# A change to a kernel

A Trainium2 kernel in raw Bass. Each change is traced through the code before it is run; then its result is given, and at the end why.

## The inputs

From the reference program:

~~~python
D_MODEL = 2048
BATCH = 1
SEQ = 256
DEPTH = 2
CHUNK = 64
N_MIXERS = 2
N_A = (DEPTH + N_MIXERS - 1) // N_MIXERS
N_B = DEPTH // N_MIXERS
NORM_EPS = 1e-6
SGU_BLOCK = 128
SGU_WIDTH = 2 * D_MODEL
SGU_GROUPS = 16
SGU_GROUP_DIM = SGU_WIDTH // SGU_GROUPS
MLA_HEADS = 16
Q_LORA_RANK = 448
KV_LORA_RANK = 512
QK_NOPE_DIM = 128
QK_ROPE_DIM = 64
V_HEAD_DIM = 128
MLA_WIDTH = MLA_HEADS * V_HEAD_DIM
ROPE_THETA = 10000.0
Q_BLOCK = 128
DEPTH_2 = 1
HG_HEADS = 8
HG_KDIM = 128
HG_VDIM = 128
HG_QF = HG_HEADS * HG_KDIM
HG_WIDTH = HG_HEADS * HG_VDIM
HG_CHUNK = 64
AT_HEADS = 16
AT_KV_HEADS = 2
AT_HEAD_DIM = 64
AT_GROUP = AT_HEADS // AT_KV_HEADS
AT_WIDTH = AT_HEADS * AT_HEAD_DIM
AT_KV_WIDTH = AT_KV_HEADS * AT_HEAD_DIM
WINDOW = 128
BLOCK = 128
D_FF = 4 * D_MODEL
EPS = 1e-6
SPLIT_SIZES = (HG_QF, HG_QF, HG_WIDTH, HG_WIDTH, AT_WIDTH, AT_KV_WIDTH, AT_KV_WIDTH, D_MODEL, D_MODEL)
D_IN = sum(SPLIT_SIZES)
_drawn_inputs = setup_inputs
def setup_inputs(seed=0):
    out = dict(first_inputs(seed))
    for name, value in second_inputs(seed + 1).items():
        if name != "x":
            out[name + "_2"] = value
    return out
def setup_inputs(seed=0):
    import zlib
    import numpy as np
    out = dict(_drawn_inputs(seed))
    spreads = {}
    factors = {'ada_b': 2.765,
     'sgu_norm_g': 5.411,
     'sgu_b_s': 4.506,
     'mla_q_norm_g': 7.779,
     'mla_kv_norm_g': 3.465,
     'q_norm_2': 3.831,
     'k_norm_2': 5.216,
     'sinks_2': 27.317}
    for name, (base, spread) in spreads.items():
        noise = np.random.default_rng([zlib.crc32(name.encode()), seed]).standard_normal(out[name].shape)
        drawn = base * np.exp(spread * noise) if base else spread * noise
        out[name] = __import__('jax').numpy.asarray(drawn.astype(out[name].dtype))
    for name, factor in factors.items():
        out[name] = (out[name] * factor).astype(out[name].dtype)
    return out
~~~

## The kernel

This version passes the check below. Parts that the changes do not touch are left out, as marked.

~~~python
from contextlib import ExitStack, contextmanager
import concourse.bass as bass
import numpy as np
from concourse import mybir
ALU = mybir.AluOpType
ACT = mybir.ActivationFunctionType
F32 = mybir.dt.float32
F32R = mybir.dt.float32r
BF16 = mybir.dt.bfloat16
U32 = mybir.dt.uint32
AX = mybir.AxisListType.X
P = 128
T = 2
S = 256
D = 2048
KT = D // P
W2 = 4096
NB = 512
EPS = 1e-6
RAWS = 4
CHUNKS = 4
CW = 1024
AHEAD = 3
# ... lines 24 to 50 left out
    def __init__(self, base=0):
        self.base, self.each, self.turn = base, 0, None
# ... lines 53 to 55 left out
class Counts:
    def __init__(self):
        self.by = {k: Count() for k in ("raw", "chunk", "acc", "stg", "tg", "ada", "nrm", "dv", "ac", "po", "head", "swa", "hg", "sq", "kept", "bsq", "sums")}
        self.raw, self.chunk, self.acc, self.stg, self.tg, self.ada, self.nrm, self.dv, self.ac, self.po, self.head, self.swa, self.hg, self.sq, self.kept, self.bsq, self.sums = self.by.values()
@contextmanager
def turns(eng, n, n_turns, **each):
# ... lines 62 to 66 left out
    wrong = {k: c.base - start[k] for k, c in n.by.items() if c.base - start[k] != c.each and not (k == "raw" and c.base == start[k])}
    assert not wrong, wrong
    for k, c in n.by.items():
        c.turn, c.base = None, start[k] + n_turns * c.each
ADA_HEAD = 8
PHASES, PHASE_W, PHASE_A = 4, 12, 8
FIRST = PHASES * PHASE_W
MIXED, HEADS_W = 128, 137
PARTIAL = 2 * 3 * PHASE_W
STAGED = PARTIAL + 2 * 59
BEFORE_FFN = STAGED - 8 * 8
SPATIAL = (0, 4, 1, 5, 2, 6, 3, 7)
HEADS = 16
HEADS_C = 2 * HEADS_W
def slot_chunks(h):
    group_ends = h % 4 == 3
    q = [("q", h + 1)]
    if h == HEADS - 1:
        return [("z", 2 * h + 1)]
    if group_ends:
        g = h // 4 + 1
        return [("k", 2 * g), ("k", 2 * g + 1)] + q + [("z", 2 * h + 1), ("v", 2 * g), ("v", 2 * g + 1), ("z", 2 * h + 2)]
    return q + [("z", 2 * h + 1), ("z", 2 * h + 2)]
def head_chunks():
    chunks = [("k", 0), ("k", 1), ("v", 0), ("v", 1), ("q", 0), ("z", 0)]
    for h in range(HEADS):
        chunks += slot_chunks(h)
    return chunks
# ... lines 95 to 100 stand in the diff
    g = chunk // 2
    if g < FIRST:
        j = g % PHASE_W
        return ADA_HEAD + g // PHASE_W * (PHASE_W + PHASE_A) + j + min(j, PHASE_A)
    return ADA_HEAD + PHASES * PHASE_A + g + (min(g, MIXED) - FIRST) // 2 + min(max(g - HEADS_W, 0), 32) // 2 + (g == MIXED - 1)
def build(nc, d, out):
    ctx = ExitStack()
    with ctx:
        def sb(name, shape, dt=F32):
            return ctx.enter_context(nc.sbuf_tensor(name, shape, dt))
        def sem(name):
            return ctx.enter_context(nc.semaphore(name))
        cst = sb("cst", [P, C_END])
        va, vb = sb("va", [P, A_ROWS]), sb("vb", [P, B_ROWS])
        mod = sb("mod", [P, 2, 48])
        cond = sb("cond", [P, KT])
        hscale = sb("hscale", [P, KT])
        gpost = sb("gpost", [P, KT])
        ones = sb("ones", [P, 1])
        rows = sb("rows", [P, 272])
# ... lines 121 to 127 stand in the diff
        a_hi = ctx.enter_context(nc.sbuf_tensor("a_hi", [P, KT, S], F32R, align_bytes=2 * CW))
        a_lo = ctx.enter_context(nc.sbuf_tensor("a_lo", [P, KT, S], F32R, align_bytes=2 * CW))
        hi = ctx.enter_context(nc.sbuf_tensor("hi", [P, CHUNKS, CW], F32R, align_bytes=2 * CW))
        lo = ctx.enter_context(nc.sbuf_tensor("lo", [P, CHUNKS, CW], F32R, align_bytes=2 * CW))
        x = sb("x", [P, T, D])
        v = sb("v", [P, T, W2])
        y = sb("y", [P, T, D])
        raw = sb("raw", [P, RAWS, 2 * CW])
        stage = sb("stage", [P, T, NB])
        tf = sb("tf", [P, 2, NB])
        acc, acc_s, acc_b = sb("acc", [P, NB]), sb("acc_s", [P, NB]), sb("acc_b", [P, NB])
        with nc.sbuf_tensor("ws", [P, 16, P], F32) as ws, nc.sbuf_tensor("wt", [P, 16, P], F32) as wt, \
                nc.sbuf_tensor("gain", [P, W2], F32) as gain:
            xt = gain[:, :].rearrange("p (k s) -> p k s", k=KT)
        with ExitStack() as over:
            def ov(name, shape):
                return over.enter_context(nc.sbuf_tensor(name, shape, F32))
            qt_all = ov("qt_all", [P, 8, S])
            kt_all = ov("kt_all", [P, 2, S])
            v_at = ov("v_at", [P, T, P])
            qt_cur = ov("qt_cur", [P, S])
            swa_s = ov("swa_s", [P, 384])
            swa_pt = ov("swa_pt", [P, 384])
            h_qf = ov("h_qf", [P, 2, T, P])
            h_k, h_g, h_v, h_gate = (ov(k, [P, T, P]) for k in ("h_k", "h_g", "h_v", "h_gate"))
            h_junk = over.enter_context(nc.sbuf_tensor("h_junk", [P, T, P], BF16))
# ... lines 154 to 160 left out
        b_hi = ctx.enter_context(nc.sbuf_tensor("b_hi", [P, KT, S], F32R, align_bytes=2 * CW))
        b_lo = ctx.enter_context(nc.sbuf_tensor("b_lo", [P, KT, S], F32R, align_bytes=2 * CW))
# ... lines 163 to 165 left out
        grow = v[:, 0, 0:D]
# ... lines 167 to 181 left out
        landed = [sem(f"raw_landed{k}") for k in range(RAWS)]
        raw_free, hi_ready, lo_ready, chunk_used = (sem(k) for k in ("raw_free", "hi_ready", "lo_ready", "chunk_used"))
# ... lines 184 to 189 left out
        n_ss, n_var, n_sd, n_rstd, n_out = (sem(k) for k in ("n_ss", "n_var", "n_sd", "n_rstd", "n_out"))
# ... lines 191 to 213 left out
        def load(sp, n, *parts):
            k = n.raw.base % RAWS
            sp.wait_ge(raw_free, n.raw.at(1))
            for place, source, adds in parts:
                sp.dma_start(place(raw[:, k, :]), source).then_inc(landed[k], adds)
            n.raw.base += 1
# ... lines 220 to 226 left out
        def sp_pairs(sp, n, w, col, n_turns, k0=0, slabs=4, ada=None):
            per = 8 * slabs // 4 + (4 if ada is not None else 0)
            with turns(sp, n, n_turns, raw=per) as i:
# ... lines 230 to 233 left out
        def _(sp):
# ... lines 235 to 262 left out
            for j, (m, col, k0) in enumerate(((w, 2 * W2, 0), (w, D, 0), (w, 2 * W2 + D, 0), (wo, 0, 0), (wo, 0, 4))):
# ... lines 264 to 282 left out
            def head_parts(kind, i, e):
                if kind == "q":
                    place = lambda c0, c1: lambda s: s[0:112, e * CW:(e + 1) * CW].rearrange("p (k n) -> p k n", k=4)[:, :, c0:c1]
# ... lines 286 to 288 left out
                if kind == "z":
                    k0, col = i % 8 * 2, 1024 + i // 8 * NB
                    return [(lambda s: s[:, e * CW:(e + 1) * CW].rearrange("p (k n) -> p k n", k=2), wk[:, k0:k0 + 2, col:col + NB])]
                col, k0 = i // 2 * 1024, i % 2 * 2
                c0 = 0 if kind == "k" else P
                return [(lambda s, k=k: s[:, e * CW + k * NB:e * CW + (k + 1) * NB].rearrange("p (j n) -> p j n", j=4),
                         ukv[:, k0 + k, col:col + 1024].rearrange("p (j n) -> p j n", n=256)[:, :, c0:c0 + P]) for k in range(2)]
            chunks = head_chunks()
# ... lines 297 to 309 left out
            for half in range(2):
                with turns(sp, n, 4, raw=8) as i:
# ... lines 312 to 315 left out
                    sp_block(sp, n, w, i * NB + (5376 + half * D))
# ... lines 317 to 320 left out
            for c in range(5):
                if c < 4:
                    sp_pairs(sp, n, d["w_up_2"][0], c * D, 2)
# ... lines 324 to 330 left out
        def hi_next(act, n, ahead=AHEAD):
            q = n.chunk.base + ahead
            r = raw_of(q)
            here = LAND * (r // RAWS + 1)
            if n.raw.turn is not None:
                here = n.raw.turn * (LAND // RAWS * n.raw.each) + here
            act.wait_ge(landed[r % RAWS], here)
            act.wait_ge(chunk_used, n.chunk.at(ahead + 1))
            nc.scalar.activation(hi[:, q % CHUNKS, :], raw[:, r % RAWS, q % 2 * CW:(q % 2 + 1) * CW],
                                 ACT.Copy).then_inc(hi_ready, 1)
        def act_steps(act, n, k, last=False):
            for s in range(k):
                if not last or s < k - AHEAD:
                    hi_next(act, n)
                n.chunk.base += 1
        def act_result(act, n, dst, func=ACT.Copy, aset=None, width=NB, normed=False):
            act.wait_ge(chunk_used, n.chunk.at(CHUNKS))
# ... lines 348 to 358 left out
        def mla_out(act, h):
            act.wait_ge(m_pv, 1 + h + 1)
            act.wait_ge(m_rcp, h + 1)
            for t in range(T):
                nc.scalar.activation(v[:, t, D + h * P:D + (h + 1) * P], ps[:, 5, t * P:(t + 1) * P], ACT.Copy,
                                     scale=m_rec[:, t:t + 1]).then_inc(m_out, 1)
        def act_pairs(act, n, n_turns, dst, func=ACT.Copy, raws=8, last=False):
            add = dict(raw=raws, chunk=16, acc=4, stg=0 if dst else 4)
# ... lines 367 to 388 left out
        def act_pairs_squared(act, n, dst, src, raws=8):
            with turns(act, n, 2, raw=raws, chunk=16, acc=4, stg=0 if dst else 4, bsq=4) as i:
# ... lines 391 to 412 left out
        def act_squares(act, n, src, ready=None):
            for t in range(T):
# ... lines 415 to 419 left out
                nc.scalar.activation(junk[:, 0:one.shape[-1]], one, ACT.Square, accum_out=ss[:, t:t + 1]).then_inc(n_ss, 1)
            n.sq.base += 2
        def act_root(act, n):
            act.wait_ge(n_var, n.nrm.base + 1)
            if n.nrm.base:
                act.wait_ge(n_rstd, n.nrm.base)
            nc.scalar.activation(sd[:, :], var[:, :], ACT.Sqrt).then_inc(n_sd, 1)
            n.nrm.base += 1
        def act_split(act, n, groups, dst, w=P, scale=None, modulated=False, fresh=False, bank=4):
            for g in range(groups):
# ... lines 430 to 436 left out
                if g == 0 and not fresh:
                    act.wait_ge(chunk_used, n.chunk.base + CHUNKS)
# ... lines 439 to 445 left out
        def act_tile_root(act, n, t):
            act.wait_ge(n_var, n.nrm.base + 1)
            act.wait_ge(n_rstd, n.nrm.base)
            nc.scalar.activation(sd[:, t:t + 1], var[:, t:t + 1], ACT.Sqrt).then_inc(n_sd, 1)
# ... lines 450 to 481 left out
        def _(act):
# ... lines 483 to 520 left out
            for k in range(1, AHEAD):
# ... lines 522 to 580 left out
            nc.scalar.activation(early[:, :], ones[:, :], ACT.Sqrt)
# ... lines 582 to 589 left out
            act.wait_ge(chunk_used, n.chunk.base + 2 + CHUNKS)
# ... lines 591 to 612 left out
            act_result(act, n, lambda t: v[:, t, D + 448:D + 960])
            act.wait_ge(acc_free, 4 + n.acc.base)
            act_squares(act, n, lambda t: v[:, t, D + 448:D + 960])
# ... lines 616 to 619 left out
            act_result(act, n, lambda t: v[:, t, D:D + 448], width=448)
            act_steps(act, n, 1)
            act.wait_ge(acc_free, 4 + n.acc.base)
            act_squares(act, n, lambda t: v[:, t, D:D + 448])
            act_root(act, n)
            act_steps(act, n, 1)
            def keys_kept():
                act.wait_ge(chunk_used, n.chunk.base + 1 + CHUNKS)
# ... lines 628 to 649 left out
            act.wait_ge(chunk_used, n.chunk.base + CHUNKS)
# ... lines 651 to 697 left out
            nc.scalar.activation(early[:, :], ones[:, :], ACT.Sqrt)
# ... lines 699 to 706 left out
            act.wait_ge(chunk_used, n.chunk.base + 2 + CHUNKS)
# ... lines 708 to 741 left out
            def mixed_turn(half, i, last=False):
# ... lines 743 to 758 left out
                act.wait_ge(chunk_used, n.chunk.at(CHUNKS))
# ... lines 760 to 792 left out
                act_result(act, n, lambda t: v[:, t, bass.ds(i * NB + half * D, NB)], ACT.Sigmoid)
            for half in range(2):
                with turns(act, n, 4 - half, raw=8, chunk=16, acc=4, swa=2, hg=1) as i:
# ... lines 796 to 834 left out
            gained(7)
            act_block_squares(act, n, x, 3)
            act_root(act, n)
            act_steps(act, n, 3)
            act_result(act, n, None, ACT.Relu, normed=True)
            for b in range(3):
                act_steps(act, n, 8)
                act_result(act, n, None, ACT.Relu, normed=True)
            for c in range(3):
                act_blocks_turning(act, n, a_hi, ACT.Relu, normed=True)
                if c < 2:
                    act_pairs(act, n, 2, None)
            act_blocks_turning(act, n, b_hi, ACT.Copy)
            for b in range(4):
                act_steps(act, n, 8, last=(b == 3))
                act_result(act, n, None)
            assert n.stg.base == STAGED
        def lo_next(dve, n, ahead=AHEAD):
            q = n.chunk.base + ahead
            r = raw_of(q)
            dve.wait_ge(hi_ready, n.chunk.at(ahead + 1))
            nc.vector.tensor_tensor(lo[:, q % CHUNKS, :], raw[:, r % RAWS, q % 2 * CW:(q % 2 + 1) * CW],
                                    hi[:, q % CHUNKS, :].bitcast(F32), ALU.subtract).then_inc(lo_ready, 1)
            if q % 2:
                raw_done(dve, n)
        def raw_done(dve, n):
# ... lines 861 to 866 stand in the diff
            dve.wait_ge(dv_step, n.dv.at())
        def ada_sum(dve, n, a, out=acc, chains=(ps[:, 6, :], acc_b[:, :])):
            k = n.raw.base % RAWS
            here = LAND * (n.raw.base // RAWS + 1)
            if n.raw.turn is not None:
                here = n.raw.turn * (LAND // RAWS * n.raw.each) + here
            dve.wait_ge(landed[k], here)
            for j in range(4):
                w, c = raw[:, k, j * NB:(j + 1) * NB], cond[:, 4 * a + j:4 * a + j + 1]
                to = chains[j % 2]
                if a or j >= 2:
                    dve.wait_ge(dv_step, n.dv.at(-1))
                    ins = nc.vector.scalar_tensor_tensor(out=out[:, :] if a == j == 3 else to, in0=w, scalar=c, in1=to, op0=ALU.mult, op1=ALU.add)
                else:
                    if n.sums.base:
                        dve.wait_ge(ada_acc, n.sums.at())
                    ins = nc.vector.tensor_scalar(to, w, c, None, ALU.mult)
                ins.then_inc(dv_step, 1)
                n.dv.base += 1
            if a == 3:
                dve.wait_ge(dv_step, n.dv.at())
                nc.vector.tensor_tensor(out[:, :], chains[0], out[:, :], ALU.add).then_inc(ada_acc, 1)
                n.sums.base += 1
            raw_done(dve, n)
        def ada_keep(dve, n, layer, col, bank=7, at=0):
            dve.wait_ge(ada_summed, n.ada.at(1))
            nc.vector.tensor_copy(mod[:, layer, bass.ds(col, 4)], ps[:, bank, at:at + 4]).then_inc(ada_kept, 1)
            n.ada.base += 1
        def dve_steps(dve, n, k, last=False, ada=False):
            for s in range(k):
                if not last or s < k - AHEAD:
                    lo_next(dve, n)
                if ada and n.chunk.base % 4 == 0:
                    ada_sum(dve, n, n.chunk.base // 4 % 4)
                n.chunk.base += 1
        def dve_root(dve, n, width):
            nc.vector.tensor_scalar(var[:, :], ss[:, :], 1.0 / width, EPS, ALU.mult, ALU.add).then_inc(n_var, 1)
# ... lines 904 to 911 left out
        def blocks_norm(dve, n):
            n.bsq.base += 8
            dve.wait_ge(block_sq, 2 + n.bsq.base)
            then(dve, n, nc.vector.tensor_reduce(ss[:, :], bss[:, :, :], AX, ALU.add))
            dve_root(dve, n, D)
        def dve_split(dve, n, groups, hi_to, lo_to, w=P, scale=None, bank0=4):
            for g in range(groups):
# ... lines 919 to 921 left out
                if scale is None:
                    ins = nc.vector.tensor_tensor(lo_to[0:w, k:k + 2, :], bank.rearrange("p (k s) -> p k s", k=2),
                                                  hi_to[0:w, k:k + 2, :].bitcast(F32), ALU.subtract)
                else:
                    for e in range(2):
                        ins = nc.vector.scalar_tensor_tensor(out=lo_to[0:w, k + e, :], in0=bank[:, e * S:(e + 1) * S], scalar=scale(k + e),
                                                             in1=hi_to[0:w, k + e, :].bitcast(F32), op0=ALU.mult, op1=ALU.subtract)
                ins.then_inc(t_lo, 1)
                n.tg.base += 1
        def dve_split_modulated(dve, n, groups, hi_to, lo_to, scale, shift):
            def rest(g):
                dve.wait_ge(t_hi, g + 1)
                k = 2 * (g - first)
                nc.vector.tensor_tensor(lo_to[:, k:k + 2, :], tf[:, g % 2, :].rearrange("p (k s) -> p k s", k=2),
                                        hi_to[:, k:k + 2, :].bitcast(F32), ALU.subtract).then_inc(t_lo, 1)
            first = n.tg.base
            for g in range(first, first + groups):
# ... lines 939 to 947 left out
                if g > first:
                    rest(g - 1)
            rest(first + groups - 1)
            n.tg.base += groups
        def dve_pairs(dve, n, n_turns, raws=8, stats=None, ada=None):
            add = dict(raw=raws, chunk=16, acc=4, ada=1 if ada else 0, dv=16 if ada else 0, sums=1 if ada else 0)
# ... lines 954 to 959 left out
                if ada:
                    ada_keep(dve, n, ada[0], i * 4 + ada[1])
        def norm_x(dve, n):
            dve_norm(dve, n, D)
            for t in range(T):
                nc.vector.tensor_scalar(y[:, t, :], x[:, t, :], rstd[:, t:t + 1], None, ALU.mult).then_inc(n_out, 1)
        def dve_blocks_turning(dve, n, hi_to, lo_to, ada=None):
            for b in range(4):
                for e in range(2):
                    dve_steps(dve, n, 3, ada=ada is not None)
                    g = 2 * b + e
                    dve_split(dve, n, 1, hi_to[:, 2 * g:2 * g + 2, :], lo_to[:, 2 * g:2 * g + 2, :])
                dve_steps(dve, n, 2, ada=ada is not None)
                n.acc.base += 2
                if ada and b % 2:
                    ada_keep(dve, n, *ada(b // 2))
        def layer_in(dve, n, layer):
            then(dve, n, nc.vector.scalar_tensor_tensor(
                out=hscale[:, :], in0=mod[:, layer, 16:32], scalar=1.0, in1=va[:, A_PRE + 16 * layer:A_PRE + 16 * layer + 16],
                op0=ALU.add, op1=ALU.mult))
            dve_split_modulated(dve, n, 8, a_hi, a_lo, scale=lambda k: hscale[:, k:k + 1], shift=lambda k: mod[:, layer, k:k + 1])
        def layer_out(dve, n, layer):
            blocks_norm(dve, n)
            for t in range(T):
                dve.wait_ge(y_gated, 8 * layer + 5 + t)
                nc.vector.scalar_tensor_tensor(out=x[:, t, :], in0=y[:, t, :], scalar=rstd[:, t:t + 1], in1=x[:, t, :],
# ... lines 986 to 992 stand in the diff
            n.nrm.base += 1
            dve.wait_ge(n_rstd, n.nrm.base)
        def dve_tile_gated(dve, t, s, frees):
            last = slice(D - NB, D)
            nc.vector.tensor_tensor(y[:, t, last], ps[:, 2 * s + t, :], grow[:, last], ALU.mult).then_inc(acc_free, frees)
        def dve_x_update(dve, t, b):
            at = slice(b * NB, (b + 1) * NB)
            nc.vector.scalar_tensor_tensor(out=x[:, t, at], in0=y[:, t, at], scalar=rstd[:, t:t + 1], in1=x[:, t, at],
                                           op0=ALU.mult, op1=ALU.add).then_inc(x_updated, 1)
        def dve_x_normal(dve, t, b):
            at = slice(b * NB, (b + 1) * NB)
            nc.vector.tensor_scalar(y[:, t, at], x[:, t, at], rstd[:, t:t + 1], None, ALU.mult).then_inc(n_out, 1)
        def dve_modulated(dve, n, i, t, p, layer, ahead):
            dve.wait_ge(t_turned, n.tg.base + ahead + 1)
            dve.wait_ge(t_kept, n.kept.base + i)
            for e in range(2):
                k = 2 * p + e
                ins = nc.vector.tensor_scalar(turned_x[:, i % 4, e, :], ps[:, 4 + i % 4, e * P:(e + 1) * P],
                                              hscale[:, k:k + 1], mod[:, layer, k:k + 1], ALU.mult, ALU.add)
            ins.then_inc(t_kept, 1)
        def dve_pair(dve, n, i, t, p, layer):
            dve.wait_ge(t_hi, n.tg.base + 1)
            to = slice(t * P, (t + 1) * P)
            if layer is None:
                for e in range(2):
                    k = 2 * p + e
                    ins = nc.vector.scalar_tensor_tensor(out=a_lo[:, k, to], in0=ps[:, 4 + i % 4, e * P:(e + 1) * P],
                                                         scalar=va[:, A_MIX + k:A_MIX + k + 1], in1=a_hi[:, k, to].bitcast(F32),
                                                         op0=ALU.mult, op1=ALU.subtract)
            else:
                ks = slice(2 * p, 2 * p + 2)
                ins = nc.vector.tensor_tensor(a_lo[:, ks, to], turned_x[:, i % 4, :, :], a_hi[:, ks, to].bitcast(F32), ALU.subtract)
# ... lines 1025 to 1033 left out
        def _(dve):
# ... lines 1035 to 1039 left out
            early = (ps[:, 6, :], ps[:, 5, :])
            ada_sum(dve, n, 0, acc, early)
            n.sq.base += 2
            dve.wait_ge(n_ss, n.sq.base)
            nc.vector.tensor_scalar(var[:, :], ss[:, :], 1.0 / D, EPS, ALU.mult, ALU.add).then_inc(n_var, 1)
            ada_sum(dve, n, 1, acc, early)
# ... lines 1046 to 1048 left out
            ada_sum(dve, n, 2, acc, early)
            ada_sum(dve, n, 3, acc, early)
            for a in range(3):
                ada_sum(dve, n, a, acc_s, early)
            ada_keep(dve, n, 0, 0)
            ada_sum(dve, n, 3, acc_s, early)
# ... lines 1055 to 1061 left out
            def split(p):
                n.kept.base += 2
                for g in range(2 * p, 2 * p + 2):
                    dve.wait_ge(t_hi, g + 1)
                    nc.vector.tensor_tensor(a_lo[:, 2 * g:2 * g + 2, :], tf[:, g % 2, :].rearrange("p (k s) -> p k s", k=2),
                                            a_hi[:, 2 * g:2 * g + 2, :].bitcast(F32), ALU.subtract).then_inc(t_lo, 1)
# ... lines 1068 to 1072 left out
            def phase_sum(m):
                j = m % PHASE_W
                if m < FIRST and j < PHASE_A:
                    ada_sum(dve, n, j % 4, (acc, acc_s)[j // 4], early)
# ... lines 1077 to 1083 left out
            for p in range(PHASES):
                for j in range(PHASE_W):
# ... lines 1086 to 1104 left out
                    if p == 3 and j == 9:
# ... lines 1106 to 1109 left out
                        nc.vector.tensor_scalar(var[:, :], agg[:, :].rearrange("p (t k) -> p t k", k=2)[:, :, 1], 1.0, EPS, ALU.mult, ALU.add).then_inc(n_var, 1)
# ... lines 1111 to 1154 left out
                                           op0=ALU.add, op1=ALU.mult).then_inc(scales, 1)
            n.bsq.base += 7
            dve.wait_ge(block_sq, 2 + n.bsq.base)
            dve_tile_ss(dve, n, 0, bss)
            dve_tile_gated(dve, 0, 1, 2)
            dve_tile_rstd(dve, n, 0)
            dve.wait_ge(y_gated, 6)
            for b in range(4):
                if b == 3:
                    dve.wait_ge(acc_free, n.acc.base + 4)
                dve_x_update(dve, 0, b)
            dve_steps(dve, n, 1)
            n.sq.base += 4
            dve.wait_ge(n_ss, n.sq.base)
            dve_tile_ss(dve, n, 0, xss)
            n.bsq.base += 1
            dve.wait_ge(block_sq, 2 + n.bsq.base)
            dve_tile_rstd(dve, n, 0)
            for b in range(2):
                dve_x_normal(dve, 0, b)
            dve_tile_ss(dve, n, 1, bss)
            dve_tile_gated(dve, 1, 1, 2)
            dve_tile_rstd(dve, n, 1)
            dve_x_update(dve, 1, 0)
            dve_pair(dve, n, 0, *PAIRS[0], 1)
            dve_x_update(dve, 1, 1)
# ... lines 1181 to 1191 stand in the diff
            n.acc.base += 2
            dve_steps(dve, n, 1)
            n.sq.base += 4
            dve.wait_ge(n_ss, n.sq.base)
            dve_tile_ss(dve, n, 1, xss)
            dve_tile_rstd(dve, n, 1)
            dve_x_normal(dve, *PIECES[2])
            dve_x_normal(dve, *PIECES[3])
            for i in range(4, 16):
                dve_pair(dve, n, i, *PAIRS[i], 1)
                if i in (4, 5, 6, 7):
                    dve_x_normal(dve, *PIECES[i])
                if i in (9, 11, 13):
                    dve_steps(dve, n, 1)
            cq = [v[:, t, D:D + 448] for t in range(T)]
            ckv = [v[:, t, D + 448:D + 960] for t in range(T)]
            dve_steps(dve, n, 4)
            n.acc.base += 2
            dve_norm(dve, n, 512)
            for t in range(T):
                nc.vector.tensor_scalar(ckv[t], ckv[t], rstd[:, t:t + 1], None, ALU.mult).then_inc(c_ready, 1)
            dve_steps(dve, n, 6)
            dve_split(dve, n, 2, b_hi[:, 4:8, :], b_lo[:, 4:8, :], scale=lambda k: va[:, A_KVG + k:A_KVG + k + 1])
            dve_steps(dve, n, 2)
            n.acc.base += 2
            dve_steps(dve, n, 1)
# ... lines 1218 to 1237 left out
            def ada_due():
                done = n.chunk.base + AHEAD - HEADS_C
                if done % 4 == 0:
                    ada_sum(dve, n, done // 4 % 4 - 1 if done % 16 else 3, acc, (acc_s[:, :], acc_b[:, :]))
            dve.wait_ge(chunk_used, n.chunk.base + CHUNKS)
# ... lines 1243 to 1253 left out
            for h in range(HEADS):
# ... lines 1255 to 1264 left out
                due = (n.chunk.base + AHEAD - HEADS_C) % 4 == 0
# ... lines 1266 to 1307 left out
            nc.vector.tensor_tensor(oml, lb, lb, ALU.subtract).then_inc(lb_diff, 1)
# ... lines 1309 to 1316 left out
            then(dve, n, nc.vector.tensor_tensor(lb, oml, oml, ALU.subtract))
# ... lines 1318 to 1323 left out
            dve.wait_ge(block_sq, 2 + n.bsq.base)
            dve_tile_ss(dve, n, 0, bss)
            dve_tile_gated(dve, 0, banks, 1)
            dve_tile_rstd(dve, n, 0)
            dve.wait_ge(y_gated, 12)
            for b in range(4):
                if b == 3:
                    dve.wait_ge(acc_free, n.acc.base + 5)
                dve_x_update(dve, 0, b)
            dve_steps(dve, n, 1)
            n.sq.base += 4
            dve.wait_ge(n_ss, n.sq.base)
            dve_tile_ss(dve, n, 0, xss)
            n.bsq.base += 1
            dve.wait_ge(block_sq, 2 + n.bsq.base)
            dve_tile_rstd(dve, n, 0)
            normal = lambda t, *blocks: [dve_x_normal(dve, t, b) for b in blocks]
            pairs = lambda *which: [dve_pair(dve, n, i, *TILE_PAIRS[i], None) for i in which]
            normal(0, 0, 1)
            dve_tile_ss(dve, n, 1, bss)
            normal(0, 2, 3)
            dve_tile_gated(dve, 1, banks, 1)
            dve_tile_rstd(dve, n, 1)
            dve_x_update(dve, 1, 0)
            dve_x_update(dve, 1, 1)
            pairs(0, 1)
# ... lines 1350 to 1356 stand in the diff
            dve.wait_ge(n_ss, n.sq.base)
# ... lines 1358 to 1367 stand in the diff
            dve_steps(dve, n, 2)
            def head_squares(k):
                h0, h1 = QK_HEADS[k]
                dve.wait_ge(acc_free, n.acc.base + 4)
                sq = v[:, :, W2 - NB:W2 - NB + 64 * (h1 - h0)]
                then(dve, n, nc.vector.tensor_tensor(sq, y[:, :, 64 * h0:64 * h1], y[:, :, 64 * h0:64 * h1], ALU.mult))
                for t in range(T):
                    ins = nc.vector.tensor_reduce(nrm[:, 0, t, h0:h1], sq[:, t, :].rearrange("p (h c) -> p h c", c=64), AX, ALU.add)
                then(dve, n, ins)
                nc.vector.tensor_scalar(nrm[:, 0, :, h0:h1], nrm[:, 0, :, h0:h1], 1.0 / 64, EPS, ALU.mult, ALU.add).then_inc(q_ss, 1)
            def head_norms(k):
                h0, h1 = QK_HEADS[k]
                dve.wait_ge(q_sd, k + 1)
                then(dve, n, nc.vector.reciprocal(nrm[:, 2, :, h0:h1], nrm[:, 1, :, h0:h1]))
                for t in range(T):
                    yh = y[:, t, 64 * h0:64 * h1].rearrange("p (h c) -> p h c", c=64)
                    ins = nc.vector.tensor_tensor(yh, yh, nrm[:, 2, t, h0:h1].unsqueeze(2).broadcast_to([P, h1 - h0, 64]), ALU.mult)
                then(dve, n, ins)
                for t in range(T):
                    yh = y[:, t, 64 * h0:64 * h1].rearrange("p (h c) -> p h c", c=64)
                    if k:
                        ins = nc.vector.tensor_tensor(yh, yh, rows[:, 128:192].unsqueeze(1).broadcast_to([P, 8, 64]), ALU.mult)
                    else:
                        for e in range(2):
                            nc.vector.tensor_tensor(kdup[:, t, :, e * 64:(e + 1) * 64], yh,
                                                    rows[:, 192:256].unsqueeze(1).broadcast_to([P, 2, 64]), ALU.mult)
                        ins = nc.vector.tensor_copy(v_at[:, t, :], y[:, t, 1152:1280])
# ... lines 1395 to 1418 left out
            def mixed_turn(half, i, last=False):
# ... lines 1420 to 1441 left out
                for k, at in ((0, 31), (1, 63)):
                    ins = nc.vector.tensor_tensor(h_d[:, k, :].rearrange("p (c s) -> p c s", s=64), cum,
                                                  cum[:, :, at:at + 1].broadcast_to([P, 4, 64]), ALU.subtract)
# ... lines 1445 to 1453 left out
                nc.vector.memset(tick[:, RAWS:RAWS + 1], 0.0)
# ... lines 1455 to 1465 left out
                nc.vector.tensor_scalar(h_n[:, 0, :], h_n[:, 0, :], 1.0 / P, EPS, ALU.mult, ALU.add).then_inc(h_v1, 1)
# ... lines 1467 to 1479 left out
            for half in range(2):
                if half:
                    heads_kept(3, 5)
                with turns(dve, n, 4 - half, raw=8, chunk=16, acc=4, swa=2, hg=1, dv=9) as i:
# ... lines 1484 to 1524 left out
                    dve_pairs(dve, n, 2)
            dve_blocks_turning(dve, n, b_hi, b_lo)
            dve_steps(dve, n, 32, last=True)
        def pool_take(pool, n, op):
            for t in range(T):
                pool.wait_ge(acc_free, n.acc.at(5 + t))
                pool.wait_ge(stage_free, n.stg.at(2))
                op(t).then_inc(stage_free, 1)
                n.stg.base += 1
            n.acc.base += 2
        def pool_pairs(pool, n, n_turns, op):
            with turns(pool, n, n_turns, acc=4, stg=4) as i:
                for b in range(2):
                    pool_take(pool, n, lambda t: op(t, lambda base: bass.ds(i * (2 * NB) + (base + b * NB), NB)))
        def tt(out_, a, b, op):
            return nc.gpsimd.tensor_tensor(out_, a, b, op)
        @block.gpsimd
        def _(pool):
            n = Counts()
            pool.sem_inc(raw_free, RAWS)
            pool.sem_inc(chunk_used, CHUNKS)
            pool.sem_inc(acc_free, 4)
            pool.sem_inc(stage_free, 2)
            for first in (ada_kept, m_pv, h_done, w_scored):
                pool.sem_inc(first, 1)
            pool.sem_inc(m_out, 2)
# ... lines 1551 to 1556 stand in the diff
            pool.wait_ge(wt_zero, 1)
            def gained(k):
                g = SPATIAL[k]
                for t in range(T):
                    pool.wait_ge(ln_scaled, 2 * k + t + 1)
                    piece = v[:, t, g * NB:(g + 1) * NB]
                    tt(piece, piece, gain[:, g * NB:(g + 1) * NB], ALU.mult).then_inc(ln_done, 1)
            n.acc.base = 2 * PHASE_W
            for p in range(1, PHASES):
                for j in range(PHASE_W):
                    place = lambda t: v[:, t, j * NB:(j + 1) * NB] if j < 8 else y[:, t, (j - 8) * NB:(j - 7) * NB]
                    pool_take(pool, n, lambda t: tt(place(t), place(t), stage[:, t, :], ALU.add))
                    if p == 3 and j == 10:
                        pool.wait_ge(gain_landed, 16)
                        gained(0)
            gained(1)
            for b in range(4):
                c = slice(b * NB, (b + 1) * NB)
                if b < 3:
                    gained(2 * b + 2)
                    gained(2 * b + 3)
                pool.wait_ge(vm_act, 2 * b + 1)
                pool.wait_ge(vm_vec, 2 * b + 1)
                pool.wait_ge(rounded, 2 * (8 + b + 1))
                for t in range(T):
                    tt(v[:, t, c], v[:, t, c], y[:, t, c], ALU.mult).then_inc(vu_done, 1)
                pool.wait_ge(vu_done, 2 * b + 2)
                pool_take(pool, n, lambda t: tt(v[:, t, c], v[:, t, c], stage[:, t, :], ALU.mult))
# ... lines 1585 to 1590 stand in the diff
                    tt(y[:, t, cols()], y[:, t, cols()], v[:, 0, cols()], ALU.mult).then_inc(y_gated, 1)
                n.bsq.base += 2
            pool.wait_ge(gate_kept, 1)
            for b in range(3):
                at = slice(b * NB, (b + 1) * NB)
# ... lines 1596 to 1601 stand in the diff
                pool.wait_ge(acc_free, n.acc.at(6))
                pool.wait_ge(m_out, 2 + 8 * (g + 1))
                for t in range(T):
                    o = v[:, t, D + g * NB:D + (g + 1) * NB]
                    tt(o, o, v[:, t, g * NB:(g + 1) * NB], ALU.mult).then_inc(y_ready, 1)
                n.acc.base += 2
            n.acc.base += 8 + 6
            pool.wait_ge(gate_kept, 2)
# ... lines 1610 to 1615 stand in the diff
            for half in range(2):
                pool.wait_ge(q_kept, (3, 5)[half])
                with turns(pool, n, 4, swa=2, hg=1, po=1, acc=4) as i:
                    pool.wait_ge(w_scored, n.swa.at(1))
                    nc.gpsimd.tensor_copy(qt_cur[:, :], qt_all[:, bass.ds(i + 4 * half, 1), :].rearrange("p a s -> p (a s)")).then_inc(q_cur, 1)
                    n.swa.base += 2
                    cols = bass.ds(i * P + half * 512, P)
                    wide = lambda a: a.unsqueeze(1).broadcast_to([P, T, P])
                    pool.wait_ge(h_in, 3 * n.hg.at() + 1)
                    tt(h_f[:, :, :], h_f[:, :, :], wide(oml[:, cols]), ALU.mult).then_inc(po_step, 1)
                    n.po.base += 1
                    pool.wait_ge(po_step, n.po.at())
                    tt(h_f[:, :, :], h_f[:, :, :], wide(lb[:, cols]), ALU.add).then_inc(h_fg, 1)
                    pool.wait_ge(h_fg, n.hg.at(1))
                    tt(h_k[:, :, :], ones[:, :].unsqueeze(1).broadcast_to([P, T, P]), h_f[:, :, :], ALU.subtract).then_inc(h_kf, 1)
                    pool.wait_ge(h_in, 3 * n.hg.at() + 3)
                    tt(h_gate[:, :, :], h_gate[:, :, :], wide(rows[:, 0:P]), ALU.mult).then_inc(h_gn, 1)
                    n.hg.base += 1
                    n.acc.base += 4
            for b in range(4):
                c, e = slice(b * NB, (b + 1) * NB), slice(D + b * NB, D + (b + 1) * NB)
                pool_take(pool, n, lambda t: tt(v[:, t, c], v[:, t, c], stage[:, t, :], ALU.mult))
                pool_take(pool, n, lambda t: tt(v[:, t, e], v[:, t, e], stage[:, t, :], ALU.mult))
                pool.wait_ge(stage_free, n.stg.at(2))
                for t in range(T):
                    tt(v[:, t, c], v[:, t, c], v[:, t, e], ALU.add).then_inc(y_ready, 1)
            add_x = lambda t, at: tt(x[:, t, at(0)], x[:, t, at(0)], stage[:, t, :], ALU.add)
            pool_pairs(pool, n, 2, add_x)
            for c in range(5):
                if c < 4:
                    pool_pairs(pool, n, 2, lambda t, at: tt(v[:, t, at(c % 2 * D)], stage[:, t, :], stage[:, t, :], ALU.mult))
# ... lines 1647 to 1657 left out
        def pe_chunk(pe, n, x2, s, k0, kts, width, first, last):
            c = n.chunk.base % CHUNKS
            pe.wait_ge(hi_ready, n.chunk.at(1))
            for t in range(T):
                for j in range(kts):
                    w = slice(j * (CW // kts), j * (CW // kts) + width)
                    for x, begins in ((x2[0], first and j == 0), (x2[1], False)):
                        nc.tensor.matmul(ps[:, 2 * s + t, 0:width], x[:, k0 + j, t * P:(t + 1) * P], hi[:, c, w], start=begins, stop=False)
            pe.wait_ge(lo_ready, n.chunk.at(1))
            for t in range(T):
                for j in range(kts):
                    w = slice(j * (CW // kts), j * (CW // kts) + width)
                    ins = nc.tensor.matmul(ps[:, 2 * s + t, 0:width], x2[0][:, k0 + j, t * P:(t + 1) * P], lo[:, c, w],
# ... lines 1671 to 1736 left out
        def pe_tile_chunk(pe, n, x2, s, k0, kts, width, t, ahead, begins, ends):
            c = (n.chunk.base + ahead) % CHUNKS
            out_ = ps[:, 2 * s + t, 0:width]
            rows_ = slice(t * P, (t + 1) * P)
            parts = [slice(j * (CW // kts), j * (CW // kts) + width) for j in range(kts)]
            pe.wait_ge(hi_ready, n.chunk.at(ahead + 1))
            for j, w in enumerate(parts):
                nc.tensor.matmul(out_, x2[0][:, k0 + j, rows_], hi[:, c, w], start=begins and j == 0, stop=False)
                nc.tensor.matmul(out_, x2[1][:, k0 + j, rows_], hi[:, c, w], start=False, stop=False)
            pe.wait_ge(lo_ready, n.chunk.at(ahead + 1))
            for j, w in enumerate(parts):
                ins = nc.tensor.matmul(out_, x2[0][:, k0 + j, rows_], lo[:, c, w], start=False, stop=ends and j == kts - 1)
# ... lines 1749 to 1778 left out
        def _(pe):
# ... lines 1780 to 1833 left out
            pe_blocks_turning(pe, n, B, cols(v, D), PARTIAL + 16, ada=True, stays=True)
# ... lines 1835 to 1879 left out
            pe_block(pe, n, A, width=448, extra={5: lambda: latent(2, cols(v, D + 448))})
            for c in range(2):
                pe.wait_ge(lo_ready, n.chunk.at(1))
                k = n.chunk.base % CHUNKS
                for j in range(8):
                    w = slice(j * P, (j + 1) * P)
                    ins = three(ps[:, 6, 0:S], a_hi[:, 8 * c + j, :], a_lo[:, 8 * c + j, :], hi[:, k, w], lo[:, k, w],
# ... lines 1887 to 1889 left out
            def keys(g):
                pe.wait_ge(t_lo, n.tg.base)
                pe.wait_ge(m_v_kept, 2 * g)
                pe.wait_ge(lo_ready, n.chunk.at(2))
                c = n.chunk.base
                for j in range(4):
                    for k in range(4):
                        w = slice(k % 2 * NB + j * P, k % 2 * NB + (j + 1) * P)
                        ins = three(ps[:, j // 2, j % 2 * S:(j % 2 + 1) * S], b_hi[:, 4 + k, :], b_lo[:, 4 + k, :],
                                    hi[:, (c + k // 2) % CHUNKS, w], lo[:, (c + k // 2) % CHUNKS, w], k == 0, k == 3, True)
# ... lines 1900 to 1905 left out
            def query(h):
                pe.wait_ge(m_qn_kept, h)
                pe.wait_ge(m_roped, h)
                pe.wait_ge(lo_ready, n.chunk.at(1))
                c = n.chunk.base % CHUNKS
                for q, o in ((0, ps[:, 4, 0:S]), (P, ps[:, 4, S:2 * S])):
                    for k in range(4):
                        w = slice(k * S + q, k * S + q + P)
                        ins = three(o, b_hi[0:112, k, :], b_lo[0:112, k, :], hi[0:112, c, w], lo[0:112, c, w], k == 0, k == 3, True)
# ... lines 1915 to 1944 left out
            heads_y = lambda g, bank=0: pe_group(pe, n, cols(v, D), g, y_ready, 2 * (g // 2 + 1), bank)
            keys(0)
            latent(4, lambda t, k: v[:, t, D + 112 * k:D + 112 * (k + 1)], 112)
# ... lines 1948 to 2126 left out
            ffn = lambda c: lambda t, k: v[:, t, c % 2 * D + k * P:c % 2 * D + (k + 1) * P]
# ... lines 2128 to 2137 left out
def kernel(**inputs):
# ... lines 2139 to 2147 left out
    out = nc.dram_tensor("out", (1, S, D), F32, kind="ExternalOutput").ap()
# ... lines 2149 to 2151 left out
~~~

## The check

Each version is built for the chip and then run in the instruction-level simulator with its race detector on. The run must end, and the outputs must be finite and agree with the reference within bounds. A version can fail by a data race, a semaphore race, a deadlock, NaN or inf, wrong values, a read of memory that it has not written, or a refusal by the build. The simulator fills memory that was never written with NaN and refuses most reads of bytes that still belong to an earlier tile. The race detector takes semaphore waits and drains, with what follows from them, as order. Queue order serves between TensorE's matmuls and transposes, except in the row-tile case below; on another engine it does not order a compute instruction's write after an earlier compute instruction's read, whatever the distance. It also counts as data races, when nothing orders them, two engines on one PSUM bank and 32-partition quadrant, reads included; two matmuls from different row tiles of one tiling mode into one bank and quadrant; and two Pool instructions in which different Q7 cores both read or both write the same 16 partitions, the cores being counted from each operand's start partition. A wait on an engine's compute instruction covers its earlier compute instructions. Most reads of SBUF or PSUM bytes last written under another tensor's name are refused, padding included.

## Change 1, to the kernel above

~~~diff
--- before.py
+++ after.py
@@ -95,6 +95,8 @@
 PIECES = ((0, 0), (0, 1), (1, 0), (1, 1), (0, 2), (1, 2), (0, 3), (1, 3))
 PAIRS = tuple((t, p) for t in range(2) for p in range(4)) + tuple((t, p) for p in range(4, 8) for t in range(2))
 TILE_PAIRS = tuple((t, p) for t in range(2) for p in range(8))
+LATENT_C = 2 * MIXED
+MIXED_C = LATENT_C + 18 + len(head_chunks()) + 32
 def turned_place(k):
     return k + 8 if k < 8 else k - 4 if k < 12 else k - 12
 def raw_of(chunk):
@@ -121,7 +123,7 @@
         ss, var, sd, rstd = (sb(k, [P, T]) for k in ("ss", "var", "sd", "rstd"))
         bss = sb("bss", [P, T, 4])
         xss = sb("xss", [P, T, 4])
-        early = sb("early", [P, 1])
+        early, eps = sb("early", [P, 1]), sb("eps", [P, 1])
         cnt = sb("cnt", [P, T, 8, 6])
         agg, nmr = sb("agg", [P, 2 * T]), sb("nmr", [P, T])
         tick = sb("tick", [P, RAWS + 1])
@@ -861,6 +863,10 @@
             k = n.raw.base % RAWS
             nc.vector.memset(tick[:, k:k + 1], 0.0).then_inc(raw_free, 1)
             n.raw.base += 1
+        def left_to_pool(n, chunk):
+            assert n.chunk.base + AHEAD == chunk
+            n.raw.base += chunk % 2
+            n.chunk.base += 1
         def then(dve, n, ins):
             ins.then_inc(dv_step, 1)
             n.dv.base += 1
@@ -986,7 +992,8 @@
                                                op0=ALU.mult, op1=ALU.add).then_inc(x_updated, 1)
         def dve_tile_ss(dve, n, t, squares):
             then(dve, n, nc.vector.tensor_reduce(ss[:, t:t + 1], squares[:, t:t + 1, :], AX, ALU.add))
-            nc.vector.tensor_scalar(var[:, t:t + 1], ss[:, t:t + 1], 1.0 / D, EPS, ALU.mult, ALU.add).then_inc(n_var, 1)
+            nc.vector.scalar_tensor_tensor(out=var[:, t:t + 1], in0=ss[:, t:t + 1], scalar=1.0 / D, in1=eps[:, :],
+                                           op0=ALU.mult, op1=ALU.add).then_inc(n_var, 1)
         def dve_tile_rstd(dve, n, t):
             dve.wait_ge(n_sd, n.nrm.base + 1)
             nc.vector.reciprocal(rstd[:, t:t + 1], sd[:, t:t + 1]).then_inc(n_rstd, 1)
@@ -1181,11 +1188,12 @@
             dve_modulated(dve, n, 2, *PAIRS[2], 1, 1)
             dve_pair(dve, n, 1, *PAIRS[1], 1)
             dve_modulated(dve, n, 3, *PAIRS[3], 1, 1)
-            dve_steps(dve, n, 1)
+            left_to_pool(n, LATENT_C + 1)
             dve_x_update(dve, 1, 2)
             dve.wait_ge(acc_free, n.acc.base + 6)
             dve_x_update(dve, 1, 3)
             dve_pair(dve, n, 2, *PAIRS[2], 1)
+            dve.wait_ge(lo_ready, LATENT_C + 2)
             dve_steps(dve, n, 1)
             dve_pair(dve, n, 3, *PAIRS[3], 1)
             n.kept.base += 16
@@ -1350,7 +1358,7 @@
             dve_x_update(dve, 1, 2)
             dve.wait_ge(acc_free, n.acc.base + 6)
             dve_x_update(dve, 1, 3)
-            dve_steps(dve, n, 1)
+            left_to_pool(n, MIXED_C + 1)
             pairs(2, 3)
             n.acc.base += 2
             n.sq.base += 4
@@ -1358,10 +1366,10 @@
             dve_tile_ss(dve, n, 1, xss)
             dve_tile_rstd(dve, n, 1)
             normal(1, 0, 1)
-            dve_steps(dve, n, 1)
+            left_to_pool(n, MIXED_C + 2)
             pairs(4, 5)
             normal(1, 2, 3)
-            dve_steps(dve, n, 1)
+            left_to_pool(n, MIXED_C + 3)
             pairs(6, 7, 8, 9, 10, 11, 12, 13)
             dve_steps(dve, n, 1)
             pairs(14, 15)
@@ -1551,6 +1559,7 @@
             pool.sem_inc(block_sq, 2)
             pool.sem_inc(w_out, 2)
             nc.gpsimd.memset(tf[:, :, :], 0.0).then_inc(set_up, 1)
+            nc.gpsimd.memset(eps[:, :], EPS)
             nc.gpsimd.memset(ones[:, :], 1.0).then_inc(set_up, 1)
             pool.wait_ge(set_up, 2)
             nc.gpsimd.memset(wt[64:128, :, 0:64], 0.0).then_inc(wt_zero, 1)
@@ -1585,6 +1594,15 @@
             for k in range(2):
                 pool_pairs(pool, n, 2, lambda t, at: tt(v[:, t, at(D)], v[:, t, at(D)], stage[:, t, :], ALU.mult))
             n.acc.base += 6
+            def rest(chunk):
+                r = raw_of(chunk)
+                pool.wait_ge(hi_ready, chunk + 1)
+                pool.wait_ge(lo_ready, chunk)
+                tt(lo[:, chunk % CHUNKS, :], raw[:, r % RAWS, chunk % 2 * CW:(chunk % 2 + 1) * CW], hi[:, chunk % CHUNKS, :].bitcast(F32),
+                   ALU.subtract).then_inc(lo_ready, 1)
+                if chunk % 2:
+                    pool.wait_ge(lo_ready, chunk + 1)
+                    nc.gpsimd.memset(tick[:, r % RAWS:r % RAWS + 1], 0.0).then_inc(raw_free, 1)
             def gate(n, cols):
                 pool.wait_ge(block_sq, n.bsq.at(4))
                 for t in range(T):
@@ -1596,6 +1614,7 @@
                 pool_take(pool, n, lambda t: tt(y[:, t, at], y[:, t, at], stage[:, t, :], ALU.add))
                 gate(n, lambda: at)
             n.bsq.base += 2
+            rest(LATENT_C + 1)
             n.acc.base += 4
             n.acc.base += 4
             for g in range(4):
@@ -1610,6 +1629,8 @@
             for b in range(3):
                 gate(n, lambda: slice(b * NB, (b + 1) * NB))
             n.bsq.base += 2
+            for k in range(1, 4):
+                rest(MIXED_C + k)
             pool.wait_ge(q_turned, 1)
             nc.gpsimd.memset(h_a[:, :, :], 0.0).then_inc(h_a_zero, 1)
             pool.wait_ge(lb_ready, 1)
~~~

### Trace

1. The hunks in order.
- `LATENT_C`, `MIXED_C`: chunk numbers 256 and 256+18+len(head_chunks())+32.
- `eps` [P,1]: a new SBUF tensor.
- `left_to_pool`: DVE skips a chunk, advancing `n.raw` on odd chunks and `n.chunk` always.
- `dve_tile_ss`: `tensor_scalar` becomes `scalar_tensor_tensor` with in1 `eps`.
- Latent stage: chunk `LATENT_C + 1` leaves DVE, and `dve.wait_ge(lo_ready, LATENT_C + 2)` is added.
- Mixed stage: chunks `MIXED_C + 1..3` leave DVE, with no wait added.
- Pool: memset of `eps`; `rest(chunk)` writes `lo` and `tick`, and increments `lo_ready` and `raw_free`; one call after the first gates and three after the second.

2. Constants. `head_chunks()` has 6 starters. Twelve ordinary slots give 3 each, the ends h=3, 7, 11 give 7 each, and h=15 gives 1: 6+36+21+1 = 64. `MIXED_C` = 256+18+64+32 = 370, even. `HEADS_C` = 274 = 256+18 agrees.

3. Does the assert in `left_to_pool` hold? At the latent stage the preceding `dve_steps(dve, n, 1)` should make chunk 256, leaving base 254, and 254+3 = 257. Following forward: chunk 258, chunk 259, three in the i loop (260 to 262), four more (263 to 266). Base is then 264 = 256+8, exactly where `n.acc.base += 2` closes the first eight-chunk block. In the mixed stage the single step before makes 370 in the mirrored place, so 371, 372, 373 follow. The asserts are consistent with the printed lines.

4. `eps`. Operands of the new instruction are `ss[:, t:t+1]`, an immediate and `eps[:, :]`, all [P,1] fp32 in SBUF from partition 0: legal, and one quadrant. The value ss/D + EPS is unchanged. Who orders the memset? It carries no increment, but the following ones memset increments `set_up`. DVE later passes `dve.wait_ge(block_sq, ...)`, whose ACT work descends from adds issued on Pool far later. Waits on those Pool instructions cover the earlier memset. The reduce into `ss` still goes through `then`, so its read is ordered. Growth is 4 bytes per partition before padding.

5. `rest(257)` data. Slot 257%4 = 1. `pool.wait_ge(hi_ready, 258)` covers ACT's hi, which itself waited for `landed` and `chunk_used` at 258, meaning chunk 253 has been used. So raw is filled, hi is written and the old lo is no longer read. The instruction has SBUF operands only, all 128 partitions from 0, and Pool may take them. The `raw` read and `lo` write close on those waits.

6. `rest(257)` on `lo_ready`. `pool.wait_ge(lo_ready, 257)` puts it after DVE's chunk 256; it raises the count to 258. DVE waits for 258 before making chunk 258, which raises it to 259. Increments alternate in order, so PE's wait at 258 can be met only by Pool. Deadlock? Pool reaches rest after six gates, which DVE already awaited through `y_gated, 6` before chunk 256. The remaining needs are hi 257 and DVE's 256; neither waits on DVE's chunk 258. No cycle is visible.

7. `lo_ready` in the mixed stage. Pool makes 371, 372, 373, raising the count to 372, 373, 374. DVE makes 374 with no explicit wait. ACT's hi for 374 needs only chunk 370 used. Before it DVE runs `pairs(6, ..., 13)`, waiting on `t_hi` for the second tile's transposes. If PE consumes chunks 371 to 373 for tile 0, through `pe_tile_chunk` and its `lo_ready` waits, before those transposes, order follows. The PE lines are left out; this stays unresolved and carries no verdict.

8. `tick`. Pool writes column r%4. The previous DVE write of that column released the raw slot through `raw_free`, SP, the DMA, `landed`, ACT and `hi_ready`; Pool waits for that. The next DVE write of the column comes four raws later by the same chain. The byte accesses are ordered if the `raw_free` counts mean what SP assumes.

9. Do they? `load` waits `sp.wait_ge(raw_free, n.raw.at(1))`: raw j needs j+1, and 4 is the starting value. `raw_of(257)`, g=128: 8+32+128+40 = 208. `raw_of(259)`, g=129: 209. SP's load of raw 212 needs 213 = 4+209, meant to be raws 0 to 208 all released. The 209th release is now Pool's; the 210th is DVE's.

10. Is DVE's release of 209 ordered after Pool's of 208? Pool: the subtract increments `lo_ready` to 258, then `pool.wait_ge(lo_ready, chunk + 1)`, then the memset increments `raw_free`. DVE waits for `lo_ready` 258, which covers the subtract and everything before it, but not the later memset. DVE then makes chunk 258, runs `dve_pair(dve, n, 3, ...)`, which waits only on ACT's `t_hi`, and makes chunk 259, which waits on `hi_ready` 260. That hi needs raw 209 landed and chunk 255 used; neither depends on Pool's memset. `raw_done` follows, incrementing `raw_free`. No printed wait joins the two increments.

11. Consequence: SP's wait for 213 can be met by Pool's increment, or by DVE's if Pool's memset is late. Would bytes be damaged? DVE had already waited for Pool's subtract, so raw slot 0 is no longer read either way; no data race on raw. The semaphore itself still has two engines racing for the same count. In time Pool's short memset should easily beat two 1024-element DVE passes, so values would probably be right, but a timing margin is not order.

12. The same test in the mixed stage. Pool releases on 371 and 373. The release before, on 369, is DVE's, and `pool.wait_ge(lo_ready, 371)` covers it. Pool's 373 release follows its `lo_ready` 374. DVE's next release is on 375, in `dve_steps(dve, n, 2)` after `pairs(14, 15)`. Even if PE order supplies `lo_ready` 374 to DVE, that again covers only the subtract. The memset after it remains unordered with DVE's.

13. Correction check on step 10: could DVE learn of the memset from another Pool semaphore? Pool's next instructions after `rest(257)` are the `y_ready` products, and DVE awaits none of Pool's work between chunks 258 and 259. `acc_free` reaches base+6 by DVE's own increment in `dve_tile_gated(dve, 1, 1, 2)`, issued before the `lo_ready` wait, so it cannot cover the memset either.

14. Weighing. Arithmetic, space, `eps`, raw and lo data hold. The firm finding is `raw_free`: two engines increment it with no order from Pool's release to DVE's next, and SP waits on the exact count between them, first at raw 212. The `lo_ready` order around chunk 374 is a second possible instance, unproved. Forecast: a semaphore race reported on `raw_free`; the doubt is whether the detector treats these increments as unordered, since the values would otherwise come out right.

Verdict before the run: it fails with a semaphore race (chance of passing: 40 in 100).

### Result

The version failed with a semaphore race.

~~~text
SemaphoreRace: DVE (I-7760) increments semaphore 104:raw_free from 213 to 214 and is not ordered after SP (I-730)'s wait for it >= 213, which can be met by Pool (I-10685) (incremented it to 213) and also by this update: on hardware the wait may pass after either.
~~~

## Trying a fix

Step 10 found this, with step 9's arithmetic: Pool's 213 releases raw 208 for SP's wait, and DVE's 214 releases raw 209 unordered. Step 12's mixed-stage twin needs the same cure: DVE must wait for Pool's `raw_free` increment, placed there before chunk 374 to order `lo_ready` too.

~~~diff
--- before.py
+++ after.py
@@ -1194,5 +1194,5 @@
             dve_x_update(dve, 1, 3)
             dve_pair(dve, n, 2, *PAIRS[2], 1)
-            dve.wait_ge(lo_ready, LATENT_C + 2)
+            dve.wait_ge(raw_free, RAWS + n.raw.base)
             dve_steps(dve, n, 1)
             dve_pair(dve, n, 3, *PAIRS[3], 1)
@@ -1372,4 +1372,5 @@
             left_to_pool(n, MIXED_C + 3)
             pairs(6, 7, 8, 9, 10, 11, 12, 13)
+            dve.wait_ge(raw_free, RAWS + n.raw.base)
             dve_steps(dve, n, 1)
             pairs(14, 15)
~~~

After `left_to_pool`, `RAWS + n.raw.base` is 213 in the latent stage and 287 in the mixed one, exactly Pool's last release. Each wait also covers Pool's earlier subtracts, so the replaced `lo_ready` wait is kept in effect. Pool's `rest` needs nothing that DVE does afterwards, so no cycle shows. The remaining risk is a different hazard in left-out lines that the first message hid. No space or increment count changes. Chance of passing: 85 in 100.

The patched version passed the check.

The pass, not repeated on a chip, confirms that a DVE wait on Pool's `raw_free` increments cures the reported race and keeps all four chunks on Pool. It orders somewhat more than the `raw_free` race needs: chunks 258 and 374, both even, release no raw slot, yet now also wait for Pool's `tick` memset. The mixed-stage wait was not tested alone, so that it was needed, for `raw_free` or for `lo_ready`, is not proven.

## Why change 1 failed

The simulator's race detector decides by order, not by time: an increment that a wait did not count is safe when it is ordered after the wait or after the increments that the wait counted. Before the change DVE made all these releases itself, one after another, so each count on `raw_free` could be reached in one way.

On a chip likely only the checker objects (not run): DVE had waited for Pool's subtract, so an early SP pass overwrites a raw slot already read, and `tick` is, in the printed lines, only written.

The trace in hindsight. The forecast was right: steps 9 and 10 decided it, and their counts and engines match the message. The result settles the doubt of step 14, whether the detector treats the two releases as unordered: it does. Step 13 relied on printed lines alone, and the message bears it out. Step 7's order around chunk 374 rested on left-out PE lines, and the failing run stopped before it and before step 12's second instance. In the patched version the wait after `pairs(6, 7, 8, 9, 10, 11, 12, 13)` follows Pool's last `lo_ready` increment there and so fixes both orders, which leaves open whether either was missing.

To carry over. When a counted release moves from one engine to another, check that the next increment by another engine is ordered, directly or through other waits, after the moved release or after the wait that counts it. A wait on an instruction that the releasing engine issues before the release does not give the first of these.
